# A change to a kernel

A Trainium2 kernel in raw Bass for eight cores. Each change is traced through the code before it is run; then its result is given, and at the end why.

## The inputs

From the reference program:

~~~python
D_MODEL = 2048
BATCH = 4
SEQ = 2048
DEPTH = 1
PLE_DIM = 256
EPS = 1e-6
NEG = -1e30
POOL_WIDTH = D_MODEL // 2
POOL_WINDOWS = (2, 4, 8, 16)
POOL_GROUPS = len(POOL_WINDOWS)
POOL_GROUP_DIM = POOL_WIDTH // POOL_GROUPS
HEAD_DIM = 128
N_HEADS = (D_MODEL // 2) // HEAD_DIM
N_KV_GROUPS = 2
HEADS_PER_GROUP = N_HEADS // N_KV_GROUPS
NSA_WIDTH = N_HEADS * HEAD_DIM
KV_WIDTH = N_KV_GROUPS * HEAD_DIM
N_BRANCH = 3
IN_WIDTH = POOL_WIDTH + NSA_WIDTH + 6 * KV_WIDTH + N_HEADS * N_BRANCH
ATTN_SCALE = HEAD_DIM ** -0.5
CMP_BLOCK = 32
CMP_STRIDE = 16
CMP_HIDDEN = 128
SEL_BLOCK = 64
N_SELECT = 16
SEL_QCHUNK = 32
WINDOW = 512
WIN_QBLOCK = 128
ROPE_THETA = 500000.0
ROPE_DIM = HEAD_DIM // 4
D_FF = -(-8 * D_MODEL // (3 * 256)) * 256
kernel_name = "hymba_pool_nsa_swiglu_ple"
def setup_inputs(seed: int = 0) -> dict:
    key = jax.random.key(seed)
    ks = jax.random.split(key, 24)
    f32 = jnp.float32
    L = DEPTH
    def nrm(k, shape, scale):
        return jax.random.normal(k, shape, f32) * scale
    def gain(k, shape):
        return 1.0 + 0.02 * jax.random.normal(k, shape, f32)
    return {
        'x': jax.random.normal(ks[0], (BATCH, SEQ, D_MODEL), f32),
        'p': jax.random.normal(ks[1], (DEPTH, BATCH, SEQ, PLE_DIM), f32),
        'in_norm_g': gain(ks[2], (L, D_MODEL)),
        'w_in': nrm(ks[3], (L, D_MODEL, IN_WIDTH), D_MODEL ** -0.5),
        'pool_w': nrm(ks[4], (L, POOL_GROUPS, POOL_GROUP_DIM, POOL_GROUP_DIM), POOL_GROUP_DIM ** -0.5),
        'pool_scale': gain(ks[5], (L, POOL_WIDTH)),
        'cmp_k_pe': nrm(ks[6], (L, CMP_BLOCK, HEAD_DIM), 0.02),
        'cmp_k_w1': nrm(ks[7], (L, CMP_BLOCK * HEAD_DIM, CMP_HIDDEN), (CMP_BLOCK * HEAD_DIM) ** -0.5),
        'cmp_k_w2': nrm(ks[8], (L, CMP_HIDDEN, HEAD_DIM), CMP_HIDDEN ** -0.5),
        'cmp_v_pe': nrm(ks[9], (L, CMP_BLOCK, HEAD_DIM), 0.02),
        'cmp_v_w1': nrm(ks[10], (L, CMP_BLOCK * HEAD_DIM, CMP_HIDDEN), (CMP_BLOCK * HEAD_DIM) ** -0.5),
        'cmp_v_w2': nrm(ks[11], (L, CMP_HIDDEN, HEAD_DIM), CMP_HIDDEN ** -0.5),
        'w_out': nrm(ks[12], (L, D_MODEL, D_MODEL), D_MODEL ** -0.5),
        'ffn_norm_g': gain(ks[13], (L, D_MODEL)),
        'w_gate': nrm(ks[14], (L, D_MODEL, D_FF), D_MODEL ** -0.5),
        'w_up': nrm(ks[15], (L, D_MODEL, D_FF), D_MODEL ** -0.5),
        'w_down': nrm(ks[16], (L, D_FF, D_MODEL), D_FF ** -0.5),
        'ple_norm_g': gain(ks[17], (L, D_MODEL)),
        'w_ple_gate': nrm(ks[18], (L, D_MODEL, D_MODEL), D_MODEL ** -0.5),
        'w_ple_proj': nrm(ks[19], (L, PLE_DIM, D_MODEL), PLE_DIM ** -0.5),
        'final_norm_g': gain(ks[20], (D_MODEL,)),
    }
~~~

## The kernel

This version passes the check below. Parts that the changes do not touch are left out, as marked.

~~~python
import numpy as np
from contextlib import ExitStack
import concourse.bass as bass
import concourse.mybir as mybir
from concourse.bass_utils import run_bass_kernel_spmd
F32 = mybir.dt.float32
BF16 = mybir.dt.bfloat16
AF = mybir.ActivationFunctionType
ALU = mybir.AluOpType
BIG = 1.0e30
SCALE = 128.0 ** -0.5
ARENA_BYTES = 212000
X_ORDER = [0, 1, 4, 6, 12, 2, 3, 5, 7, 13, 14, 15, 8, 9, 10, 11]
NQ_FF = [(0, 12), (12, 22), (22, 34), (34, 44)]
class Signal:
# ... lines 16 to 20 left out
    def up(self, point):
        self.n += 1
        self.counts[point] = self.n
        return self.sem, 1
    def landed(self, point):
        self.n += 16
        self.counts[point] = self.n
        return self.sem, 16
    def at(self, point):
        return self.sem, self.counts[point] if self.counted else 1
class Arena:
# ... lines 32 to 34 left out
    def view(self, off, shape, dtype=F32, parts=128):
        shape = list(shape)
        n = int(np.prod(shape))
        nb = n * (2 if dtype == BF16 else 4)
        assert off % 4 == 0 and nb % 4 == 0, (off, nb)
        assert off + nb <= self.nbytes, ("arena overflow", off, nb)
        ap = self.t[0:parts, off // 4:(off + nb) // 4]
        if dtype == BF16:
            ap = ap.bitcast(BF16)
        if len(shape) == 2:
            ap = ap.rearrange("p (a b) -> p a b", a=shape[0])
        elif len(shape) == 3:
            ap = ap.rearrange("p (a b c) -> p a b c", a=shape[0], b=shape[1])
        elif len(shape) == 4:
            ap = ap.rearrange("p (a b c d) -> p a b c d", a=shape[0], b=shape[1], c=shape[2])
        return ap
# ... lines 51 to 63 left out
def plan_projection():
    plan = []
# ... lines 66 to 73 left out
        before = tenant.get(b)
# ... lines 75 to 88 left out
    def step(new=None):
# ... lines 90 to 99 left out
    def proj(kind, lt, extra=()):
        b, before = bank((kind, lt))
# ... lines 102 to 178 left out
        b, before = bank((5, i))
# ... lines 180 to 187 left out
        proj(4, 2 * i + 1, first.pop(0) if i in (3, 5, 6) else [])
    kept = len(plan)
    while begun or moved:
# ... lines 191 to 197 stand in the diff
    for oi in range(16):
        ot = oi % 8
        ltq = 2 * ot + 1
        w0 = max(0, ltq - 4)
        ntot = ltq + 1 + (ltq + 1 - w0)
        at = {}
        if oi + 1 < 16:
            nxt = [("c0", oi + 1), ("c1", oi + 1), ("c1b", oi + 1)]
            if (oi + 1) % 8 >= 4:
                nxt += [("c2", oi + 1), ("c3", oi + 1)]
            for k, f in enumerate(nxt):
                at.setdefault((0, min(6, 3 + ot), min(6, 3 + ot), 8, ntot - 3)[k], []).append(f)
        n = 0
        for br in (1, 2):
            kts = list(range(0 if br == 1 else w0, ltq + 1))
            kts = [ltq] + kts[:-1] if len(kts) > 2 else kts
            for si, kt in enumerate(kts):
                steps.append((oi, br, kt, si, len(kts)))
                extra.append(at.get(n, []))
                n += 1
    fill = []
    waiting = []
    for gi in range(4):
        for q in range(4):
            for cc in range(2):
                n = (gi * 4 + q) * 2 + cc
# ... lines 224 to 228 left out
    plan = []
# ... lines 230 to 252 left out
    credit = 0.0
    loaded = False
    deferred = []
    nbank = 0
    for i in range(len(steps) + AHEAD):
        if i < len(steps):
            for f in extra[i]:
                if f[0] == "c0":
                    plan.append(f + (nbank,))
                    nbank += 1
                elif f[0] == "c3":
                    on7(f)
                else:
                    plan.append(f)
            plan.append(("A", i, nbank) + steps[i])
# ... lines 268 to 270 left out
        if credit >= 1.0 and len(fill) > 1:
            due = pour()
            credit -= 1.0
# ... lines 274 to 279 stand in the diff
            plan.append(("B", j) + steps[j])
            if si == nst - 1:
                plan.append(("ev", oi, br))
                if br == 2:
# ... lines 284 to 295 left out
    plan = []
# ... lines 297 to 423 left out
def emit(counts, counted):
# ... lines 425 to 431 left out
    wU_d = din("wU", [8, 128, 16 * 128])
# ... lines 433 to 442 left out
    wout_d = din("wout", [4, 128, 16 * 512])
# ... lines 444 to 459 left out
    A = Arena(nc, ARENA_BYTES)
    banks = st.enter_context(nc.psum_tensor("ps", [128, 4096], F32))[:].rearrange("p (b c) -> p b c", b=8)
    ps = [banks[:, i, :] for i in range(8)]
    psb = [p.bitcast(BF16) for p in ps]
    def signal(name):
        return Signal(st.enter_context(nc.semaphore(name)), counts.setdefault(name, {}), counted)
    def flat(ap):
        return ap.rearrange("p a b -> p (a b)")
    CONST_END = 26624
    CC = Carver(A, 0, CONST_END, "const")
    tri = CC.take([3, 128], BF16)
    ident = tri[:, 0, :]
    diag = tri[:, 1, :]
    upst = tri[:, 2, :]
    cvalid = CC.take([1024], BF16)
    Emat = CC.take([16, 128], BF16)
# ... lines 476 to 479 left out
    vb = CC.take([8])
# ... lines 481 to 497 left out
    PC = Carver(A, CONST_END, ARENA_BYTES, "persist")
    Q_OFF = PC.p
    qT = PC.take([2, 8, 4, 128], BF16)
    K_OFF = PC.p
    kall = PC.take([8, 2048], BF16)
    v1 = PC.take([4, 16, 132], BF16)
    YMIX_OFF = PC.p
# ... lines 505 to 509 left out
    SLOT = {"A": T0 + 65536, "B": YMIX_OFF + 16384, "C": Q_OFF}
    END0 = T0 + 65536 + 16384
# ... lines 512 to 531 left out
    kph = kall[:, 4:8].rearrange("p r (l n) -> p r l n", l=16)
    w1 = [A.view(YMIX_OFF + 8192 * i, [32, 128], BF16) for i in range(2)]
    x_, y_, z_ = (hid[:, i, 0:254] for i in range(3))
    wA, wB, wC = (A.view(SLOT[c], [16, 512], BF16) for c in "ABC")
    w_of = {0: wA, 1: wB, 2: wC, 3: wA, 4: wB}
    AC = Carver(A, K_OFF + 16384, K_OFF + 32768, "attn")
    negT = AC.take([4, 128], BF16)
    PTc = AC.take([4, 128], BF16)
    ocmp = [AC.take([4, 128]) for _ in range(2)]
    osel = AC.take([4, 128])
# ... lines 542 to 555 stand in the diff
    wo = [A.view(T0 + 16384 * (1 + q), [16, 512], BF16) for q in range(4)]
    hres = [A.view(CONST_END + m * 4096, [2, 512], F32) for m in range(16)]
    a2T = [A.view(T0 + 16384, [16, 512], BF16), A.view(T0 + 32768, [16, 512], BF16)]
    wgu = [A.view(T0, [16, 256], BF16), A.view(T0 + 8192, [16, 256], BF16),
           A.view(D_END, [16, 256], BF16), A.view(D_END + 8192, [16, 256], BF16)]
    hT = A.view(T0 + 49152, [12, 1024], BF16)
    wdn = [A.view(D_END + 16384, [12, 512], BF16), A.view(T0 + 49152 + 24576, [12, 512], BF16)]
    wdx = A.view(T0, [12, 512], BF16)
# ... lines 564 to 567 left out
    sqL = flat(diagr)
    GF = Carver(A, GF_OFF, GF_OFF + 8192, "gf")
    pT = GF.take([2, 1024], BF16)
    wpp = [GF.take([2, 512], BF16) for _ in range(2)] + [A.view(T0 + 49152 + 32768 + 2048 * i, [2, 512], BF16) for i in range(2)]
    sgt = [A.view(D_END + 28672 + 2048 * i, [512], F32) for i in range(2)]
    wpg = [A.view(D_END, [16, 512], BF16), A.view(T0, [16, 512], BF16),
           A.view(T0 + 49152, [16, 512], BF16), A.view(T0 + 49152 + 16384, [16, 512], BF16)]
    outt = [A.view(D_END + 16384 + 2048 * i, [512], F32) for i in range(6)] + [A.view(D_END + 2048 * i, [512], F32) for i in range(8)]
    og = A.view(T0, [16, 256], F32)
    bcS = A.view(T0 + 16384, [256], F32)
    bcZ = A.view(T0 + 16384 + 1024, [512], F32)
    l_gcol, l_tri, l_idf, l_cos, l_sin, l_invc, l_psc, l_vb, l_selb, l_cval, l_E = (
        signal("l_" + n) for n in "gcol tri idf cos sin invc psc vb selb cval E".split())
    l_xs = [signal(f"l_xs{i}") for i in range(4)]
    l_w = {(c, s): signal(f"l_w{c}{s}") for c in "ABC" for s in range(4)}
    l_pe = [signal(f"l_pe{i}") for i in range(2)]
    l_w1 = [signal(f"l_w1{i}") for i in range(2)]
    l_w2 = [signal(f"l_w2{i}") for i in range(2)]
# ... lines 586 to 591 stand in the diff
    l_gu = [signal(f"l_gu{i}") for i in range(4)]
    l_dn = [signal(f"l_dn{i}") for i in range(2)]
    l_dx = signal("l_dx")
    l_pg = [l_wo[q] for q in range(4)]
    l_pp = [l_wU[q] for q in range(4)]
    d_out = [l_h[k] for k in range(14)]
    d_og = [signal("d_og0"), l_h[14], signal("d_og2"), l_h[15], signal("d_og4"), l_cos]
    pe_grp, pe_tr, pe_st, pe_bc, pe_cb, pe_hid, pe_co = (signal("pe_" + n) for n in "grp tr st bc cb hid co".split())
    pe_s, pe_c1, pe_pv, pe_yt, pe_neg, pe_u, pe_yp = (signal("pe_" + n) for n in "s c1 pv yt neg u yp".split())
    pe_blk, pe_ns, pe_nb = (signal("pe_" + n) for n in "blk ns nb".split())
    a_sq, a_xg, a_ev, a_rt, a_bc, a_cb, a_hid, a_z, a_gate = (signal("a_" + n) for n in "sq xg ev rt bc cb hid z gate".split())
    a_exp, a_yp, a_sq2, a_ns, a_sg, a_gain, a_bcS = (signal("a_" + n) for n in "exp yp sq2 ns sg gain bcS".split())
    a_gz, a_bcZ, p_nz = signal("a_gz"), signal("a_bcZ"), signal("p_nz")
    v_xg, v_acc, v_st, v_rsc, v_dg, v_rt, v_rope, v_ev, v_co = (signal("v_" + n) for n in "xg acc st rsc dg rt rope ev co".split())
    v_rs, v_o1, v_o2, v_c1, v_top, v_sel, v_neg, v_yt, v_u, v_fin = (signal("v_" + n) for n in "rs o1 o2 c1 top sel neg yt u fin".split())
# ... lines 607 to 610 left out
    P2, end_yt, nbank = plan_attention()
# ... lines 612 to 617 left out
    def sync(s):
        def load_x(n):
            s.dma_start(out=flat(xs[n % 4]), in_=xin_d[n]).then_inc(*l_xs[n % 4].landed(n))
        s.dma_start(out=flat(gcol), in_=gcol_d).then_inc(*l_gcol.landed(0))
        for n in range(4):
            load_x(n)
        for step in P1:
# ... lines 625 to 630 left out
            elif step == ("consts", 0):
                s.dma_start(out=ident_f, in_=c_tri_d[:, 0:128]).then_inc(*l_idf.landed(0))
                s.dma_start(out=flat(cos2), in_=c_cos_d).then_inc(*l_cos.landed(0))
                s.dma_start(out=flat(sin2), in_=c_sin_d).then_inc(*l_sin.landed(0))
            elif step == ("consts", 1):
                s.dma_start(out=flat(invc), in_=c_invc_d).then_inc(*l_invc.landed(0))
                s.dma_start(out=pscale, in_=pscale_d).then_inc(*l_psc.landed(0))
                s.dma_start(out=vb, in_=c_vb_d).then_inc(*l_vb.landed(0))
                s.dma_start(out=flat(selbias), in_=c_selbias_d).then_inc(*l_selb.landed(0))
        def load_h(m):
            s.dma_start(out=flat(hres[m]), in_=xT_d[m]).then_inc(*l_h[m].landed("h"))
        score_of = {}
        value_of = {}
        for step in P2:
# ... lines 645 to 653 left out
        s.wait_ge(*pe_pv.at(value_of[0, 2]))
# ... lines 655 to 660 left out
        s.wait_ge(*pe_pv.at(value_of[1, 2]))
# ... lines 662 to 664 left out
        for step in P3:
# ... lines 666 to 671 left out
            elif step[0] == "nx" and step[5] is not None:
# ... lines 673 to 679 left out
                s.dma_start(out=out_d[m][:, t * 512 + c0:t * 512 + c1], in_=outt[b][:, 0:c1 - c0]).then_inc(*d_out[b].landed(("o", base + m)))
            elif step[0] == "tail":
                for gi, (m0, m1) in enumerate(GRP):
# ... lines 683 to 685 left out
                    s.dma_start(out=out_d[m0:m1, :, 768:1024].rearrange("m p t -> p m t"), in_=og[:, m0:m1]).then_inc(*d_og[gi].landed(("og", gi)))
# ... lines 687 to 691 left out
    def gpsimd(p):
        p.memset(ones_f, 1.0).then_inc(*p_one.up(0))
        p.memset(nstt[:, 7, :], 1e-6).then_inc(*p_one.up(1))
        def load_w(slot, key):
            w, src = {"A": wA, "B": wB, "C": wC}[slot], wB_d[key]
            for u in range(4):
                p.dma_start(out=flat(w[:, 4 * u:4 * u + 4, :]), in_=src[:, 2048 * u:2048 * (u + 1)]).then_inc(*l_w[slot, u].landed(key))
        load_w("A", 0)
        p.dma_start(out=flat(tri), in_=c_tri_d).then_inc(*l_tri.landed(0))
        p.memset(v1[:, :, :, 128:132], 1.0).then_inc(*p_v1.up(0))
# ... lines 702 to 706 left out
        for kv, (w1d, w2d, ped) in enumerate([(w1k_d, w2k_d, pek_d), (w1v_d, w2v_d, pev_d)]):
            p.dma_start(out=peT[kv], in_=ped).then_inc(*l_pe[kv].landed(0))
# ... lines 709 to 711 left out
            p.dma_start(out=flat(w1[kv]), in_=w1d).then_inc(*l_w1[kv].landed(0))
            p.dma_start(out=w2[kv], in_=w2d).then_inc(*l_w2[kv].landed(0))
        p.memset(vcmp1, 0.0).then_inc(*p_cmp.up("v"))
        p.memset(kcmpT, 0.0).then_inc(*p_cmp.up("k"))
        for g in range(2):
            p.wait_ge(*p_cmp.at("v"))
            p.dma_start(out=vcmp1[:, g, 129:161], in_=c_overlap_d).then_inc(*l_ovl[g].landed(0))
# ... lines 719 to 724 left out
        p.dma_start(out=cvalid, in_=c_cvalid_d).then_inc(*l_cval.landed(0))
        p.dma_start(out=flat(Emat), in_=c_E_d).then_inc(*l_E.landed(0))
        for step in P1:
            if step[0] == "hid" and step[2] == 1:
                kv = step[1]
                p.wait_ge(*a_hid.at((kv, 1)))
                p.tensor_tensor(out=y_, in0=y_, in1=x_, op=ALU.mult).then_inc(*p_y.up((kv, 0)))
                p.wait_ge(*p_y.at((kv, 0)))
                p.tensor_tensor(out=y_, in0=y_, in1=x_, op=ALU.add).then_inc(*p_y.up((kv, 1)))
            elif step[0] == "gelu":
                kv = step[1]
                p.wait_ge(*a_z.at(kv))
                for g in range(2):
                    p.tensor_tensor(out=geluT[:, 2 * kv + g, 0:127], in0=z_[:, 127 * g:127 * g + 127], in1=x_[:, 127 * g:127 * g + 127], op=ALU.mult).then_inc(*p_gelu.up((kv, g)))
        p.wait_ge(*p_gelu.at((1, 1)))
        p.dma_start(out=flat(wgates), in_=wG_d).then_inc(*l_wg.landed(0))
        p.wait_ge(*pe_hid.at(1))
# ... lines 742 to 750 stand in the diff
                n = step[1]
                gi, q, cc = n // 8, n // 2 % 4, n % 2
                cur = ubuf[n % 2]
                sh = 1
                k = 0
                while sh < 2 << gi:
# ... lines 757 to 762 left out
                    dst = sbuf2[k % 2]
                    p.tensor_tensor(out=dst[:, :, sh:144], in0=cur[:, :, sh:144], in1=cur[:, :, 0:144 - sh], op=ALU.add).then_inc(*p_u.up((n, k)))
                    cur = dst
# ... lines 766 to 774 stand in the diff
                p.wait_ge(*v_o1.at(oi))
                p.tensor_tensor(out=osel, in0=ocmp[oi % 2], in1=osel, op=ALU.add).then_inc(*p_oa.up(oi))
            elif step[0] == "ev":
                oi = step[1]
                p.wait_ge(*p_oa.at(oi))
                p.wait_ge(*v_o2.at(oi))
                if oi >= 2:
                    p.wait_ge(*pe_yt.at(oi - 2))
# ... lines 783 to 789 stand in the diff
            p.dma_start(out=flat(wgu[i]), in_=wg_d[g]).then_inc(*l_gu[i].landed(g))
# ... lines 791 to 796 stand in the diff
        for step in P3:
            if step[0] in ("o", "d", "f"):
                how = step[-1]
                if how is not None and how[1] not in ("first", "last"):
# ... lines 801 to 805 left out
                    if added is not None:
# ... lines 807 to 816 left out
            elif step[0] == "ldd":
# ... lines 818 to 820 left out
                p.dma_start(out=flat(wdn[k % 2]), in_=wd_d[fq * 4 + mq]).then_inc(*l_dn[k % 2].landed(k))
            elif step[0] == "ldx":
                p.wait_ge(*pe_blk.at(step[1] + 1))
                p.dma_start(out=flat(wdx), in_=wd_d[14]).then_inc(*l_dx.landed(0))
            elif step[0] == "pg":
                q, blk = step[1:]
                p.wait_ge(*pe_blk.at(blk + 1 if q == 0 else blk))
                p.dma_start(out=flat(wpp[q]), in_=wpp_d[q]).then_inc(*l_pp[q].landed("pp"))
                p.dma_start(out=flat(wpg[q]), in_=wpg_d[q]).then_inc(*l_pg[q].landed("pg"))
            elif step[0] == "nx" and step[2] == 0 and step[5] is not None and step[4] >= 16 - NPZ:
# ... lines 831 to 835 left out
                p.tensor_tensor(out=outt[b], in0=hres[m][:, 0, :], in1=bcZ, op=ALU.mult).then_inc(*p_nz.up(m))
            elif step[0] == "tail":
                p.wait_ge(*a_bcS.at(0))
                for m in range(NPG):
                    p.tensor_tensor(out=og[:, m], in0=hres[m][:, 1, 256:512], in1=bcS, op=ALU.mult).then_inc(*p_og.up(m))
    def scalar(a):
# ... lines 842 to 852 left out
        def evict(step):
# ... lines 854 to 857 left out
            if kind == 1:
                if lt == 0:
                    a.wait_ge(*p_v1.at(0))
                a.activation(out=v1[:, :, lt, 0:128], in_=p4, func=AF.Copy, scale=rsc[:, lt:lt + 1]).then_inc(*a_ev.up((kind, lt)))
            else:
                if nth >= 6:
                    a.wait_ge(*pe_tr.at(nth - 2))
                a.activation(out=staged(nth), in_=p4, func=AF.Copy, scale=rsc[:, lt:lt + 1]).then_inc(*a_ev.up((kind, lt)))
        for step in P1:
            if step[0] == "prep":
# ... lines 868 to 873 left out
                a.activation(out=xg[:, d, ch * 512:(ch + 1) * 512], in_=xs[n % 4][:, 1, :], func=AF.Copy, scale=gcol[:, 3, d:d + 1]).then_inc(*a_xg.up(n))
# ... lines 875 to 888 left out
            elif step[0] == "hid" and step[2] == 1:
# ... lines 890 to 895 left out
                a.activation(out=x_, in_=ps[7][:, 0:254], func=AF.Identity, bias=cbias[:, kv, 0:1]).then_inc(*a_hid.up((kv, 0)))
                a.wait_ge(*a_hid.at((kv, 0)))
                a.activation(out=y_, in_=x_, func=AF.Square, scale=0.044715 ** 0.5).then_inc(*a_hid.up((kv, 1)))
            elif step[0] == "gelu":
                kv = step[1]
                a.wait_ge(*p_y.at((kv, 1)))
                a.activation(out=z_, in_=y_, func=AF.Sigmoid, scale=1.5957691216057308).then_inc(*a_z.up(kv))
            elif step[0] == "gate":
# ... lines 904 to 906 left out
                a.activation(out=gsig[:, i, :], in_=ps[b][:, 0:24], func=AF.Sigmoid, scale=rsc[:, lt:lt + 1]).then_inc(*a_gate.up(i))
            elif step[0] == "c0":
                a.wait_ge(*pe_s.at(("c", 0)))
                a.activation(out=flat(PTc), in_=ps[7][:], func=AF.Exp, scale=SCALE).then_inc(*a_exp.up(("c", 0)))
        for step in P2:
            if step[0] == "eva":
                evict(step)
            elif step[0] == "c0":
                _, oi, k = step
                a.wait_ge(*pe_s.at(k))
                a.wait_ge(*pe_c1.at((oi - 1, 3)))
                a.activation(out=flat(PTc), in_=ps[k % 2][:], func=AF.Exp, scale=SCALE).then_inc(*a_exp.up(k))
            elif step[0] == "A":
# ... lines 920 to 937 stand in the diff
                a.wait_ge(*pe_yp.at(m))
                if m == 0:
                    a.wait_ge(*l_psc.at(0))
                for dch in range(2):
                    ch = gi * 2 + dch
                    a.activation(out=ymixT[:, ch, q * 256:(q + 1) * 256], in_=ps[6][:, dch * 256:(dch + 1) * 256], func=AF.Copy, scale=pscale[:, ch:ch + 1]).then_inc(*a_yp.up((m, dch)))
        def square(how, n, m, pc):
            if how is None:
# ... lines 946 to 960 left out
        for step in P3:
# ... lines 962 to 984 left out
            elif step[0] == "ns":
# ... lines 986 to 991 left out
                a.activation(out=nstt[:, k, 4:4 + nj], in_=ps[6][:, 0:nj], func=AF.Sqrt, scale=1.0 / 2048, bias=nstt[:, 7, 0:1]).then_inc(*a_ns.up(k))
            elif step[0] == "gain":
                m = step[1]
                a.activation(out=hres[m][:, 1, 256:512], in_=hres[m][:, 1, 256:512], func=AF.Copy, scale=gcol[:, 2, m:m + 1]).then_inc(*a_gain.up(m))
# ... lines 996 to 998 left out
            elif step[0] == "gain0":
                m = step[1]
                a.activation(out=hres[m][:, 0, :], in_=hres[m][:, 0, :], func=AF.Copy, scale=gcol[:, 2, m:m + 1]).then_inc(*a_gz.up(m))
            elif step[0] == "root":
                a.activation(out=nstt[:, 7, 4:5], in_=ones_f[:, 0:1], func=AF.Sqrt)
            elif step[0] == "tail":
                a.wait_ge(*pe_nb.at(6))
                a.activation(out=bcS, in_=ps[nb_last % 6][:, 0:256], func=AF.Copy).then_inc(*a_bcS.up(0))
                for gi, (m0, m1) in enumerate(GRP):
                    if gi % 2 == 0:
# ... lines 1009 to 1012 left out
                        a.dma_start(out=out_d[m0:m1, :, 768:1024].rearrange("m p t -> p m t"), in_=og[:, m0:m1]).then_inc(*d_og[gi].landed(("og", gi)))
# ... lines 1014 to 1017 left out
    def vector(v):
        def rotate(step):
# ... lines 1020 to 1032 left out
            v.scalar_tensor_tensor(out=t1, in0=src[:, :, 0:32], scalar=r1, in1=c2, op0=ALU.mult, op1=ALU.mult).then_inc(*v_rt.up((nth, 0)))
            v.scalar_tensor_tensor(out=t2[:, :, 0:16], in0=src[:, :, 16:32], scalar=r1, in1=sA, op0=ALU.mult, op1=ALU.mult).then_inc(*v_rt.up((nth, 1)))
            v.scalar_tensor_tensor(out=t2[:, :, 16:32], in0=src[:, :, 0:16], scalar=r1, in1=sB, op0=ALU.mult, op1=ALU.mult).then_inc(*v_rt.up((nth, 2)))
            v.wait_ge(*v_rt.at((nth, 2)))
            v.tensor_tensor(out=staged(nth)[:, 0:nh, 0:32], in0=t1, in1=t2, op=ALU.add).then_inc(*v_rope.up(nth))
        def keep(step):
# ... lines 1039 to 1044 left out
            elif kind == 2:
                v.tensor_copy(out=kall[:, 0:4, lt * 128:(lt + 1) * 128], in_=pin).then_inc(*v_ev.up(nth))
            else:
                v.tensor_copy(out=qT[:, kind - 3, lt // 2], in_=pin).then_inc(*v_ev.up(nth))
        for step in P1:
            if step[0] == "prep":
# ... lines 1051 to 1056 left out
                v.tensor_scalar(out=xg[:, d, ch * 512:(ch + 1) * 512], in0=xs[n % 4][:, 0, :], scalar1=gcol[:, 3, d:d + 1], scalar2=None, op0=ALU.mult).then_inc(*v_xg.up(n))
# ... lines 1058 to 1065 left out
            elif step[0] == "stat1":
                ch = step[1]
                v.wait_ge(*pe_st.at(ch))
                v.tensor_scalar(out=stt0[:, ch, 0:4], in0=ps[7][:, 0:4], scalar1=1.0 / 2048, scalar2=1e-6, op0=ALU.mult, op1=ALU.add).then_inc(*v_st.up(ch))
                v.wait_ge(*a_rt.at(ch))
                v.reciprocal(out=rsc[:, 4 * ch:4 * ch + 4], in_=stt0[:, ch, 4:8]).then_inc(*v_rsc.up(ch))
            elif step[0] == "diag":
# ... lines 1073 to 1078 left out
                for j in range(4):
                    v.tensor_scalar(out=diag0[:, j], in0=ident_f, scalar1=rsc[:, 4 * ch + j:4 * ch + j + 1], scalar2=None, op0=ALU.mult).then_inc(*v_dg.up((ch, j)))
# ... lines 1081 to 1092 left out
            elif step[0] == "gate" and step[1] == 7:
                v.wait_ge(*a_gate.at(7))
                v.reciprocal(out=flat(gsig), in_=flat(gsig)).then_inc(*v_rs.up("gates"))
            elif step[0] == "c1":
# ... lines 1097 to 1102 stand in the diff
            elif step[0] == "evb":
                keep(step)
            elif step[0] == "c1":
# ... lines 1106 to 1110 left out
            elif step[0] == "c2":
# ... lines 1112 to 1121 left out
                v.wait_ge(*v_top.at((oi, 2)))
                v.max(out=m16[ii][:, 8:16], in_=impw[ii]).then_inc(*v_top.up((oi, 3)))
                v.wait_ge(*v_top.at((oi, 3)))
# ... lines 1125 to 1130 stand in the diff
                    v.wait_ge(*p_neg.at(0))
                v.wait_ge(*pe_neg.at(oi))
                v.tensor_copy(out=negT[0:32, oi % 8 - 4], in_=psb[7][0:32, 512:640]).then_inc(*v_neg.up(oi))
            elif step[0] == "ev":
                oi, br = step[1:]
                bk = 2 * br
                v.wait_ge(*pe_pv.at(end_of[oi, br]))
                r_ = branch_scale(v, oi, br, [(0, 4, heads(bk, 129, 128, 129))])
                if oi:
                    v.wait_ge(*p_ob.at(oi - 1))
                weigh(v, osel if br == 1 else oloc, heads(bk, 129, 0, 128), r_[:, 1, :]).then_inc(*(v_o1 if br == 1 else v_o2).up(oi))
            elif step[0] == "yt":
                transposed(v, step[1])
            elif step[0] == "u1":
# ... lines 1145 to 1149 left out
                v.tensor_tensor(out=ubuf[n % 2], in0=ps6u, in1=rstdB[:, 2 * q:2 * q + 2, :], op=ALU.mult).then_inc(*v_u.up(n))
            elif step[0] == "fin":
# ... lines 1152 to 1158 left out
                if q == 0:
                    v.scalar_tensor_tensor(out=pl.rearrange("p (a b) -> p a b", a=2), in0=cur[:, :, 16:144], scalar=0.5 / (1 << gi), in1=ubuf[n % 2][:, :, 16:144], op0=ALU.mult, op1=ALU.subtract).then_inc(*v_fin.up((n, 0)))
                    if n == 0:
                        v.wait_ge(*l_invc.at(0))
                    v.tensor_tensor(out=ptmp, in0=cur[:, 0, 16:32], in1=invc[:, gi, :], op=ALU.mult).then_inc(*v_fin.up((n, 1)))
                    v.wait_ge(*v_fin.at((n, 1)))
                    v.tensor_tensor(out=pl[:, 0:16], in0=ptmp, in1=ubuf[n % 2][:, 0, 16:32], op=ALU.subtract).then_inc(*v_fin.up(n))
                else:
                    v.scalar_tensor_tensor(out=pl.rearrange("p (a b) -> p a b", a=2), in0=cur[:, :, 16:144], scalar=0.5 / (1 << gi), in1=ubuf[n % 2][:, :, 16:144], op0=ALU.mult, op1=ALU.subtract).then_inc(*v_fin.up(n))
        for step in P3:
# ... lines 1169 to 1176 left out
            elif step[0] == "g":
# ... lines 1178 to 1180 left out
                v.tensor_tensor(out=hT[:, ci, t * 512:(t + 1) * 512], in0=ps[(n + 1) % 6][:], in1=sgt[ss % 2], op=ALU.mult).then_inc(*v_mul.up(ss))
# ... lines 1182 to 1185 left out
            elif step[0] == "f":
# ... lines 1187 to 1191 left out
                v.tensor_tensor(out=g_, in0=ps[(n + 1) % 6][:, 0:c1 - c0], in1=g_, op=ALU.mult).then_inc(*v_fm.up((gs, 0)))
                v.wait_ge(*v_fm.at((gs, 0)))
                v.tensor_tensor(out=h, in0=g_, in1=h, op=ALU.add).then_inc(*v_add.up(n))
            elif step[0] == "ns":
# ... lines 1196 to 1202 left out
                for j in range(nj):
                    v.tensor_scalar(out=diagr[:, j], in0=ident_f, scalar1=nstt[:, k, 8 + j:9 + j], scalar2=None, op0=ALU.mult).then_inc(*v_nd.up((k, j)))
            elif step[0] == "nx":
# ... lines 1206 to 1221 left out
                v.scalar_tensor_tensor(out=dst, in0=hres[m][:, t, c0:c1], scalar=gcol[:, gi, m:m + 1], in1=ps[7][:, 0:c1 - c0], op0=ALU.mult, op1=ALU.mult).then_inc(*v_nx.up((k, m)))
            elif step[0] == "tail":
                v.wait_ge(*a_bcS.at(0))
                for m in range(NPG, 16):
                    v.scalar_tensor_tensor(out=og[:, m], in0=hres[m][:, 1, 256:512], scalar=gcol[:, 2, m:m + 1], in1=ps[nb_last % 6][:, 0:256], op0=ALU.mult, op1=ALU.mult).then_inc(*v_og.up(m))
# ... lines 1227 to 1230 left out
    def branch_scale(v, oi, br, dens):
# ... lines 1232 to 1235 left out
        for i, (h0, h1, ap) in enumerate(dens):
            over_gate = gsig[:, oi % 8, s0 + 3 * h0:s0 + 3 * h1 - 2:3]
            if h1 - h0 == 4:
                v.scalar_tensor_tensor(out=pairs(r_[:, 0, :]), in0=ap[:, :, :, 0], scalar=1e-30, in1=pairs(over_gate), op0=ALU.add, op1=ALU.mult).then_inc(*v_rs.up((oi, br, i)))
            else:
                v.scalar_tensor_tensor(out=r_[:, 0, h0:h1], in0=ap, scalar=1e-30, in1=over_gate, op0=ALU.add, op1=ALU.mult).then_inc(*v_rs.up((oi, br, i)))
        v.wait_ge(*v_rs.at((oi, br, len(dens) - 1)))
        v.reciprocal(out=r_[:, 1, :], in_=r_[:, 0, :]).then_inc(*v_rs.up((oi, br, "r")))
        v.wait_ge(*v_rs.at((oi, br, "r")))
# ... lines 1245 to 1277 left out
    def transposed(v, oi):
        g, ot = oi // 8, oi % 8
# ... lines 1280 to 1283 left out
    for step in P2:
        if step[0] in ("c1", "ev"):
# ... lines 1286 to 1289 left out
    for i, step in enumerate(P3):
        if step[0] in ("o", "d", "f"):
# ... lines 1292 to 1295 left out
    def tensor(t):
# ... lines 1297 to 1321 left out
        for step in P1:
# ... lines 1323 to 1413 left out
            elif step[0] == "c1":
                t.wait_ge(*a_exp.at(("c", 0)))
# ... lines 1416 to 1421 left out
        def bank_free(k):
            if k >= 2:
                t.wait_ge(*a_exp.at(k - 2))
# ... lines 1425 to 1446 left out
        for step in P2:
# ... lines 1448 to 1453 left out
            elif step[0] == "c1":
                oi = step[1]
                t.wait_ge(*a_exp.at(exp_no[oi]))
# ... lines 1457 to 1462 left out
            elif step[0] == "c3":
# ... lines 1464 to 1466 left out
                t.transpose(out=psb[7][0:32, 512:640], in_=selbf[oi % 2], identity=ident).then_inc(*pe_neg.up(oi))
            elif step[0] == "A":
                _, i, k, oi, br, kt, si, nst = step
# ... lines 1470 to 1476 stand in the diff
                    t.wait_ge(*v_ev.at(copy_no[3, 15]))
                    t.wait_ge(*a_ev.at((1, 15)))
                if chosen and si == 1:
                    t.wait_ge(*v_neg.at(oi))
# ... lines 1481 to 1496 stand in the diff
                    else:
                        bank_left(last_in[2])
                        bank_left(last_in[3])
                elif si == 0:
                    if oi < 15:
                        t.wait_ge(*v_c1.at(compressed_read(oi + 1)))
# ... lines 1503 to 1509 stand in the diff
                transposes(step[1])
            elif step[0] in ("u0", "u1"):
                n = step[1]
                gi, q, cc = n // 8, n // 2 % 4, n % 2
                c = gi * 2 + cc
                h = 8 if step[0] == "u1" else 0
# ... lines 1516 to 1524 stand in the diff
                m, before = step[1:]
                gi, q = m // 4, m % 4
# ... lines 1527 to 1530 left out
                for dch in range(2):
                    for cc in range(2):
                        mm = t.matmul(ps[6][:, dch * 256:(dch + 1) * 256], lhsT=poolw[:, gi, cc, dch * 128:(dch + 1) * 128], rhs=pooled[m % 2][:, cc, :], start=(cc == 0 and dch == 0), stop=(cc == 1), skip_group_check=True)
                mm.then_inc(*pe_yp.up(m))
        left = {}
        def block_bank(n):
# ... lines 1537 to 1546 left out
            elif n < 2:
                t.wait_ge(*a_exp.at(nbank - 2 + (n - nbank) % 2))
# ... lines 1549 to 1554 left out
        for step in P3:
# ... lines 1556 to 1558 left out
            elif step[0] == "o":
# ... lines 1560 to 1562 left out
                if q not in seen:
                    seen.add(q)
                    t.wait_ge(*l_wo[q].at("wo"))
# ... lines 1566 to 1572 left out
            elif step[0] == "g":
# ... lines 1574 to 1577 left out
                for w_, b in ((i, n), (i + 1, n + 1)):
# ... lines 1579 to 1582 left out
                    for dc in range(16):
                        if ("a", tt) not in seen:
                            t.wait_ge(*v_nx.at((tt, dc)))
# ... lines 1586 to 1607 left out
            elif step[0] == "f":
# ... lines 1609 to 1625 left out
                for dc in range(16):
                    if ("f", tt) not in seen:
                        t.wait_ge(*v_nx.at((2 + tt, dc)))
# ... lines 1629 to 1659 left out
    def compressed_scores(t, oi, b):
        g, ot = oi // 8, oi % 8
# ... lines 1662 to 1664 left out
    def compressed_values(t, oi):
        for r in range(4):
            b, c0 = cmp_at(oi, r)
            t.matmul(ps[b][:, c0:c0 + 161], lhsT=PTc[:, r, :], rhs=vcmp1[:, oi // 8, 0:161], start=(r in ((0, 3) if oi == 0 else (0, 2))), stop=True, skip_group_check=True).then_inc(*pe_c1.up((oi, r)))
# ... lines 1669 to 1673 left out
    for step in P1:
# ... lines 1675 to 1678 left out
            last_in[step[2]] = (5, step[1])
        elif step[0] == "evb" and step[3] == 1 and ("c1", 0) not in last_in:
            copied6 = step[4]
# ... lines 1682 to 1687 stand in the diff
    ss = None
    order = {}
    for step in P3:
# ... lines 1691 to 1694 left out
        if step[0] in ("o", "d", "f") and step[-1] is not None:
            pc = step[5]
            how = step[-1]
            for piece in ((2, 3) if pc == 1 else (pc,)):
                o = order.setdefault(piece, [None, None])
# ... lines 1700 to 1719 left out
def _consts(th):
# ... lines 1721 to 1746 left out
    for kt in range(16):
        E[2 * kt + k // 64, kt, k] = 30000.0
    ident = np.eye(128, dtype=f32)
    diag = (k[:, None] <= k[None, :]).astype(f32)
    upst = (k[:, None] > k[None, :]).astype(f32)
    vb = np.full((128, 8), 0.0 if th == 1 else -30000.0, f32)
# ... lines 1753 to 1767 left out
def _prep_shared(w_in, pool_w, pool_scale, cmp_k_pe, cmp_k_w1, cmp_k_w2, cmp_v_pe, cmp_v_w1, cmp_v_w2, w_out,
# ... lines 1769 to 1784 left out
    wo = np.concatenate([w_out[0][:, m * 128:(m + 1) * 128] for m in X_ORDER], 1)
# ... lines 1786 to 1832 left out
~~~

## The check

Each version is built for the chip and then run in the instruction-level simulator with its race detector on. The run must end, and the outputs must be finite and agree with the reference within bounds. A version can fail by a data race, a semaphore race, a deadlock, NaN or inf, wrong values, a read of memory that it has not written, or a refusal by the build. The simulator fills memory that was never written with NaN and refuses most reads of bytes that still belong to an earlier tile.

## Change 1, to the kernel above

~~~diff
--- before.py
+++ after.py
@@ -191,7 +191,11 @@
         step()
     return plan[:kept], plan[kept:]
 FRATE = 80.0 / 150.0
-AHEAD = 3
+AHEAD = 5
+def cut(step):
+    oi, br, kt, si, nst = step
+    ltq = 2 * (oi % 8) + 1
+    return 1 if kt == ltq else 2 if br == 2 and kt == ltq - 4 else 0
 def plan_attention():
     steps = []
     extra = []
@@ -274,6 +278,9 @@
         if len(fill) <= 1 and not loaded:
             plan.append(("wo",))
             loaded = True
+        j = i - 2
+        if 0 <= j < len(steps) and cut(steps[j]):
+            plan.append(("M", j, cut(steps[j])))
         j = i - AHEAD
         if j >= 0:
             oi, br, kt, si, nst = steps[j]
@@ -542,14 +549,14 @@
     oloc = AC.take([4, 128])
     obf = [AC.take([4, 128], BF16) for _ in range(2)]
     poolw = AC.take([4, 2, 256], BF16)
-    PT = [A.view(END0 + 1024 * i, [4, 128], BF16) for i in range(4)]
+    PT = [A.view(END0 + 1024 * i, [4, 128], BF16) for i in range(-4, 4)]
     HID_OFF = GF_OFF + 4608
     ubuf = [A.view(HID_OFF + 1152 * i, [2, 144]) for i in range(2)]
     wgates = A.view(HID_OFF + 2304, [16, 24], BF16)
     sbuf2 = [A.view(8192, [2, 144]), A.view(8192 + 1152, [2, 144])]
     ptmp = A.view(8192 + 2304, [16])
     pooled = [A.view(8192 + 2304 + 64, [2, 256], BF16), A.view(W2_OFF, [2, 256], BF16)]
-    Uc = [A.view(SLOT["A"] + 4096 * i, [16, 128], BF16) for i in range(4)]
+    Uc = [A.view(SLOT["A"] + 4096 * i, [16, 128], BF16) for i in range(3)]
     xg8 = xg.rearrange("p d (a b) -> p d a b", a=8)
     ps6u = ps[6][:, 0:288].rearrange("p (a b) -> p a b", a=2)
     D_END = CONST_END + 65536
@@ -586,6 +593,7 @@
     l_ovl = [signal(f"l_ovl{i}") for i in range(2)]
     l_wg, l_pw = signal("l_wg"), signal("l_pw")
     l_wU = [signal(f"l_wU{i}") for i in range(4)]
+    v_cut, v_line = signal("v_cut"), signal("v_line")
     l_wo = [signal(f"l_wo{i}") for i in range(4)]
     l_pT = signal("l_pT")
     l_h = [l_xs[m] if m < 4 else signal(f"l_h{m}") for m in range(16)]
@@ -742,9 +750,9 @@
         p.dma_start(out=poolw.rearrange("p a b c -> p (a b c)"), in_=poolw_d).then_inc(*l_pw.landed(0))
         p.memset(flat(negT), 0.0).then_inc(*p_neg.up(0))
         def load_u(c):
-            p.dma_start(out=flat(Uc[c % 4]), in_=wU_d[c]).then_inc(*l_wU[c % 4].landed(c))
+            p.dma_start(out=flat(Uc[c % 3]), in_=wU_d[c]).then_inc(*l_wU[c % 3].landed(c))
         p.wait_ge(*pe_grp.at((3, 15)))
-        for c in range(4):
+        for c in range(3):
             load_u(c)
         for step in P2:
             if step[0] == "u1":
@@ -766,9 +774,9 @@
                     sh *= 2
                     k += 1
                 c = gi * 2 + cc
-                if q == 3 and c < 4:
+                if q == 3 and c < 5:
                     p.wait_ge(*pe_u.at(n))
-                    load_u(c + 4)
+                    load_u(c + 3)
             elif step[0] == "ev" and step[2] == 1:
                 oi = step[1]
                 p.wait_ge(*v_c1.at(("o", oi)))
@@ -783,7 +791,7 @@
                 p.tensor_tensor(out=obf[oi % 2], in0=osel, in1=oloc, op=ALU.add).then_inc(*p_ob.up(oi))
             elif step[0] == "wo":
                 p.wait_ge(*pe_u.at(31))
-                for q in range(4):
+                for q in range(3):
                     p.dma_start(out=flat(wo[q]), in_=wout_d[q]).then_inc(*l_wo[q].landed("wo"))
         def load_gu(g):
             i = (g % 2) * 2
@@ -791,6 +799,8 @@
             p.dma_start(out=flat(wgu[i + 1]), in_=wu_d[g]).then_inc(*l_gu[i + 1].landed(g))
         p.wait_ge(*v_fin.at(31))
         p.wait_ge(*v_sel.at(15))
+        p.wait_ge(*pe_pv.at(max(exp_of)))
+        p.dma_start(out=flat(wo[3]), in_=wout_d[3]).then_inc(*l_wo[3].landed("wo"))
         p.dma_start(out=flat(pT), in_=pT_d).then_inc(*l_pT.landed(0))
         load_gu(0)
         added = None
@@ -920,18 +930,18 @@
                 _, i, k, oi, br, kt, si, nst = step
                 first = kt == 0 and not (br == 1 and oi % 8 >= 4)
                 a.wait_ge(*pe_s.at(k))
-                if i >= 4:
-                    a.wait_ge(*pe_pv.at(i - 4))
-                elif i == 0:
+                if i >= 8:
+                    a.wait_ge(*pe_pv.at(i - 8))
+                elif i == 4:
                     a.wait_ge(*pe_tr.at(45))
-                elif i == 2:
+                elif i == 6:
                     a.wait_ge(*v_rope.at(47))
                 if first:
                     if i < 2:
                         a.wait_ge(*l_vb.at(0))
-                    a.activation(out=PT[i % 4].rearrange("p r t -> p (r t)"), in_=ps[k % 2][:], func=AF.Exp, scale=SCALE, bias=vb[:, 0:1]).then_inc(*a_exp.up(k))
+                    a.activation(out=PT[i % 8].rearrange("p r t -> p (r t)"), in_=ps[k % 2][:], func=AF.Exp, scale=SCALE, bias=vb[:, 0:1]).then_inc(*a_exp.up(k))
                 else:
-                    a.activation(out=PT[i % 4].rearrange("p r t -> p (r t)"), in_=ps[k % 2][:], func=AF.Exp, scale=SCALE).then_inc(*a_exp.up(k))
+                    a.activation(out=PT[i % 8].rearrange("p r t -> p (r t)"), in_=ps[k % 2][:], func=AF.Exp, scale=SCALE).then_inc(*a_exp.up(k))
             elif step[0] == "yp":
                 m = step[1]
                 gi, q = m // 4, m % 4
@@ -1097,6 +1107,7 @@
                 scale_compressed(v, 0)
             elif step[0] == "c1b":
                 weigh_compressed(v, 0)
+        v.tensor_scalar(out=tri[:, 1:3, :], in0=tri[:, 1:3, :], scalar1=0.0, scalar2=3.0e38, op0=ALU.is_ge, op1=ALU.mult).then_inc(*v_line.up(0))
         for step in P2:
             if step[0] == "eva":
                 rotate(step)
@@ -1125,6 +1136,12 @@
                 v.tensor_scalar(out=m16[ii][:, 15:16], in0=m16[ii][:, 15:16], scalar1=-1.0e29, scalar2=None, op0=ALU.max).then_inc(*v_top.up((oi, 4)))
                 v.wait_ge(*v_top.at((oi, 4)))
                 v.tensor_scalar(out=selbf[ii], in0=impb[ii], scalar1=m16[ii][:, 15:16], scalar2=1.0, op0=ALU.is_ge, op1=ALU.subtract).then_inc(*v_sel.up(oi))
+            elif step[0] == "M":
+                i = step[1]
+                v.wait_ge(*a_exp.at(exp_of[i]))
+                v.wait_ge(*v_line.at(0))
+                m = tri[:, step[2], :]
+                v.tensor_tensor(out=PT[i % 8], in0=PT[i % 8], in1=m.unsqueeze(1).to_broadcast([128, 4, 128]), op=ALU.min).then_inc(*v_cut.up(i))
             elif step[0] == "c3":
                 oi = step[1]
                 if oi == 4:
@@ -1470,7 +1487,6 @@
                 g, ot = oi // 8, oi % 8
                 ltq = 2 * ot + 1
                 row = (0 if br == 1 else 2) + g
-                m = diag if kt == ltq else upst if br == 2 and kt == ltq - 4 else None
                 chosen = br == 1 and ot >= 4 and kt < ltq
                 if i == 0:
                     t.wait_ge(*v_ev.at(copy_no[2, 15]))
@@ -1481,16 +1497,17 @@
                     if oi == 4:
                         t.wait_ge(*l_E.at(0))
                 bank_free(k)
-                mm = t.matmul(ps[k % 2][:], lhsT=kall[:, row, kt * 128:(kt + 1) * 128], rhs=qT[:, g, ot].rearrange("p r t -> p (r t)"), start=True, stop=(m is None and not chosen))
+                mm = t.matmul(ps[k % 2][:], lhsT=kall[:, row, kt * 128:(kt + 1) * 128], rhs=qT[:, g, ot].rearrange("p r t -> p (r t)"), start=True, stop=not chosen)
                 if chosen:
-                    mm = t.matmul(ps[k % 2][:].rearrange("p (r t) -> p r t", r=4), lhsT=Emat[:, kt, :], rhs=negT[:, ot - 4].unsqueeze(1).to_broadcast([128, 4, 128]), start=False, stop=(m is None))
-                if m is not None:
-                    mm = t.matmul(ps[k % 2][:].rearrange("p (r t) -> p r t", r=4), lhsT=ident, rhs=m.unsqueeze(1).to_broadcast([128, 4, 128]), start=False, stop=True)
+                    mm = t.matmul(ps[k % 2][:].rearrange("p (r t) -> p r t", r=4), lhsT=Emat[:, kt, :], rhs=negT[:, ot - 4].unsqueeze(1).to_broadcast([128, 4, 128]), start=False, stop=True)
                 mm.then_inc(*pe_s.up(k))
             elif step[0] == "B":
                 _, i, oi, br, kt, si, nst = step
                 vk = (0 if br == 1 else 2) + oi // 8
-                t.wait_ge(*a_exp.at(exp_of[i]))
+                if i in masked:
+                    t.wait_ge(*v_cut.at(i))
+                else:
+                    t.wait_ge(*a_exp.at(exp_of[i]))
                 if si == 0 and br == 1:
                     if oi:
                         t.wait_ge(*v_o1.at(oi - 1))
@@ -1503,7 +1520,7 @@
                     else:
                         t.wait_ge(*v_o2.at(14))
                 for r in range(4):
-                    mm = t.matmul(ps[2 * br + r // 2][:, 129 * (r % 2):129 * (r % 2) + 129], lhsT=PT[i % 4][:, r, :], rhs=v1[:, vk, kt, 0:129], start=(si == 0 and r % 2 == 0), stop=(si == nst - 1), skip_group_check=True)
+                    mm = t.matmul(ps[2 * br + r // 2][:, 129 * (r % 2):129 * (r % 2) + 129], lhsT=PT[i % 8][:, r, :], rhs=v1[:, vk, kt, 0:129], start=(si == 0 and r % 2 == 0), stop=(si == nst - 1), skip_group_check=True)
                 mm.then_inc(*pe_pv.up(i))
             elif step[0] == "yt":
                 left7(step[2])
@@ -1516,9 +1533,9 @@
                 if h == 0:
                     left6(step[2])
                     if q == 0:
-                        t.wait_ge(*l_wU[c % 4].at(c))
+                        t.wait_ge(*l_wU[c % 3].at(c))
                 for dc in range(h, h + 8):
-                    mm = t.matmul(ps6u, lhsT=Uc[c % 4][:, dc, :], rhs=xg8[:, dc, 2 * q:2 * q + 2, 112:256], start=(dc == 0), stop=(dc == 15))
+                    mm = t.matmul(ps6u, lhsT=Uc[c % 3][:, dc, :], rhs=xg8[:, dc, 2 * q:2 * q + 2, 112:256], start=(dc == 0), stop=(dc == 15))
                 if h:
                     mm.then_inc(*pe_u.up(n))
             elif step[0] == "yp":
@@ -1682,6 +1699,7 @@
         elif step[0] == "c1":
             last_in["c1", 0] = copied6
     exp_of = {step[1]: step[2] for step in P2 if step[0] == "A"}
+    masked = {step[1] for step in P2 if step[0] == "M"}
     exp_no = {step[1]: step[2] for step in P2 if step[0] == "c0"}
     hidden = {}
     summed = {}
~~~

### Trace

1. Diff, hunk by hunk.
   - `AHEAD` 3 to 5, and `cut(step)` returns 1, 2 or 0.
   - `plan_attention` appends `("M", j, ...)` at `j = i - 2`.
   - `PT` grows to 8 tiles, from END0-4096 to END0+4096. `Uc` drops to 3 tiles of 4096 bytes in slot A.
   - New semaphores `v_cut`, `v_line`.
   - GpSimd: `load_u` uses modulo 3. `wo[3]` leaves the `("wo",)` step and loads after the last `pe_pv`.
   - ScalarE: the ring wait is `i - 8`, and the first-use waits move to i = 4 and i = 6.
   - VectorE: `tri[:, 1:3]` is rewritten as 0 or 3e38, and a new `M` step takes a min on `PT[i % 8]`.
   - TensorE: mask matmuls are removed, B waits `v_cut` for masked steps, and `PT` and `Uc` take new moduli.
   - `masked` is derived from P2.

2. PT memory. `SLOT["A"]` is T0+65536 and END0 is T0+81920, so slot A holds 16384 bytes. Three `Uc` tiles end at T0+77824 = END0-4096, exactly where `PT[0]` starts. `PT[4]` starts at END0, the old `PT[0]`; the waits on `pe_tr.at(45)` and `v_rope.at(47)` move to i = 4 and 6, the same bytes. Could `PT[0]` overwrite wA while projection weights are still read? A(0) on TensorE waits `v_ev.at(copy_no[3, 15])`, which lies after projection (3, 15), the last user of wA under `w_of`. ScalarE then waits `pe_s`. The order is carried.

3. `wo[3]` occupies T0+65536 to T0+81920, covering all of `Uc` and `PT[0..3]`. GpSimd waited `pe_u.at(31)` in the `wo` step and now `pe_pv.at(max(exp_of))`. Matmuls complete in program order according to the Trainium skill's TensorE page, so the last PV covers the earlier PT reads. ScalarE writes to PT precede their PV. This closes.

4. Uc ring. c = 0, 1, 2 go to slots 0, 1, 2. At n = 6 (c = 0, q = 3), `load_u(3)` refills slot 0 after `pe_u.at(6)`; c = 3 is first read at n = 9. At n = 14 (c = 2), `load_u(5)` refills slot 2. The last load is `load_u(7)`, at c = 4. `l_wU[0]` counts c = 0, 3, 6 as 16, 32, 48, each issued after TensorE consumed the previous. The ring holds.

5. M arithmetic. `tri[:, 1:3]` becomes (value >= 0) times 3e38, finite in bf16. The mask constants were additive; their final scaling is in left-out lines, and with an allowed entry of 0 and a negative forbidden one the result is 3e38 or 0. `min` then leaves the exponential or gives 0. Both inputs start at partition 0, so the quadrant rule is not engaged. The M instruction waits `a_exp` and `v_line`; B waits `v_cut.at(i)`, raised in queue order. Each B reads a PT that M or ScalarE finished.

6. PT reuse. A(i) waits `pe_pv(i - 8)`, and B(i - 8) is planned at iteration i - 3, before A(i). M(i - 2) follows A(i - 2) and precedes B(i - 2) at iteration i + 3. No cycle here.

7. AHEAD against the compressed steps. The list `at` is unchanged: c1 and c1b of `oi + 1` sit at n = `min(6, 3 + ot)` and are appended before `("A", i, ...)`; B(i - AHEAD) is appended after A. Step counts: oi = 0 has ltq = 1, so 2 + 2 = 4 steps, i = 0..3. oi = 1 has ltq = 3, so 4 + 4 = 8 steps, i = 4..11. The entries c1(2), c1b(2) sit at n = min(6, 4) = 4, so i = 8.
   - Before: B(3), the last PV of oi = 0 branch 2, comes at i = 3 + 3 = 6, with `("ev", 0, 2)` right behind. c1(2) at i = 8 comes later.
   - After: B(3) comes at i = 3 + 5 = 8, after the extras of iteration 8. The order is c1(2), c1b(2), A(8), M(6), B(3), ev(0, 2).
   So c1(2) now precedes the end of branch 2 of oi = 0.

8. Does c1(2) need that eviction? Branch 2 accumulates in `ps[2 * br + r // 2]`, banks 4 and 5. At si = 0 of branch 2, TensorE waits `v_c1.at(compressed_read(oi + 1))` when oi < 15, and `v_o2.at(14)` when oi = 15, where no c1(16) exists. This fits one reading: the compressed values of oi + 1 use banks 4 and 5 between branch 2 of oi - 1 and branch 2 of oi, and the wait on `v_o2(oi - 1)` travels through c1(oi + 1). The body of `cmp_at` and the waits of the TensorE c1 step (lines 1457 to 1462) are left out, but for oi = 1..14 no printed wait of branch 2 names the preceding eviction.

9. Following c1(2). TensorE must have `v_o2.at(0)` before writing banks 4 and 5. VectorE raises it in `("ev", 0, 2)`, after `pe_pv.at(end_of[0, 2])`, that is B(3). B(3) stands behind c1(2) in the TensorE program. TensorE therefore waits on VectorE, which waits on a PV that TensorE has not reached. VectorE itself has c1(2) ahead of ev(0, 2) in its queue, and c1(2) waits for compressed values TensorE never produces. The wait never ends on any schedule.

10. Could another place rescue the order? The printed loop handles `c0` and `c3` specially and appends every other entry at once, so `deferred` does not hold c1. Middle trip: oi = 4 has ot = 4 and c1 at n = 6, while the previous oi ends at n = 4; that is in order. oi = 8 (ot = 0, n = 3) and oi = 9 (n = 4) repeat the fault. For oi = 0 no earlier branch exists. Last trip: oi = 15 has no c1. The fault is first met at i = 8.

11. Were the TensorE wait absent, c1(2) with `start=True` would clear and overwrite the open sums of oi = 0 left by B(2), giving a race or wrong values. The unchanged c1 code had to order that write against VectorE's read of the same banks, so a wait is far more probable.

12. Weighing. The ring sizes, `wo[3]`, `Uc` and the min mask all close. The lookahead of 5 passes the c1 position of 4, placing the compressed matmuls ahead of the PV whose eviction they require. The expected first failure is a standstill between TensorE and VectorE early in attention; the remaining doubt is the unprinted wait.

Verdict before the run: it deadlocks (chance of passing: 7 in 100).

### Result

The version deadlocked.

~~~text
DeadlockException: Deadlock detected!
simulate(): machine quiescent with 5 timeline(s) still parked — deadlock:
  Core 0: DVE waits for PE, PE waits for DVE.
  Core 0: DVE is stuck at I-14032 (EventSemaphore, just before kernel.py:1256): pe_c1 (Sem178) is 8 and must be >= 12. PE I-2932 (Matmult, kernel.py:1685) would add 1, but comes 1 instruction after I-2931, where PE is stuck; 55 more instructions would add to it.
  Core 0: PE is stuck at I-2931 (EventSemaphore, just before kernel.py:1685): v_o2 (Sem217) is 0 and must be >= 1. DVE I-14044 (TensorTensor, kernel.py:1264) would add 1, but comes 12 instructions after I-14032, where DVE is stuck; 15 more instructions would add to it.
  Core 0: PL is stuck at I-127 (EventSemaphore, just before kernel.py:791): v_o2 (Sem217) is 0 and must be >= 1. DVE I-14044 (TensorTensor, kernel.py:1264) would add 1, but comes 12 instructions after I-14032, where DVE is stuck; 15 more instructions would add to it.
  Core 0: SP is stuck at I-933 (EventSemaphore, just before kernel.py:649): pe_s (Sem177) is 11 and must be >= 117. PE I-2937 (Matmult, kernel.py:1500) would add 1, but comes 6 instructions after I-2931, where PE is stuck; 220 more instructions would add to it.
  Core 0: ACT is stuck at I-11976 (EventSemaphore, just before kernel.py:944): pe_s (Sem177) is 11 and must be >= 12. PE I-2937 (Matmult, kernel.py:1500) would add 1, but comes 6 instructions after I-2931, where PE is stuck; 220 more instructions would add to it.
~~~

## Trying a fix

Steps 7 to 10 found it: `pe_c1` 8 lacks the four products of c1(2), and PE waits `v_o2` >= 1, from ev(0, 2) behind B(3). Every c1 from c1(2) on is needed at offset `AHEAD` or later; for oi = 8, with four steps, offset 5 lies in oi = 9.

~~~diff
--- before.py
+++ after.py
@@ -206,4 +206,7 @@
         ntot = ltq + 1 + (ltq + 1 - w0)
         at = {}
+        late = max(AHEAD, min(6, 3 + ot)) if oi else 3
+        if oi == 9:
+            at[AHEAD - 4] = [("c1", 9), ("c1b", 9)]
         if oi + 1 < 16:
             nxt = [("c0", oi + 1), ("c1", oi + 1), ("c1b", oi + 1)]
@@ -211,5 +214,7 @@
                 nxt += [("c2", oi + 1), ("c3", oi + 1)]
             for k, f in enumerate(nxt):
-                at.setdefault((0, min(6, 3 + ot), min(6, 3 + ot), 8, ntot - 3)[k], []).append(f)
+                if oi == 8 and k in (1, 2):
+                    continue
+                at.setdefault((AHEAD - 4 if oi == 9 else 0, late, late, 8, ntot - 3)[k], []).append(f)
         n = 0
         for br in (1, 2):
~~~

B of the preceding query tile ends at offset 4, so c1 at 5 or 6 follows its eviction and still precedes branch 2. c1(9) moves to offset 1 of oi = 9, before c0(10), which keeps the order of `PTc`; oi = 0 keeps offset 3. The new risks are the unprinted placement of fills and transposes under the longer lookahead, and a later race or wrong value in the masks that the standstill hid. Chance of passing: 77 in 100.

The patched version passed the check.

The run confirms that the new order ends, races nowhere and gives right values; a chip run was not made. The patch cures the fault: c1(2), c1(9) and c1(10), each with its c1b, are moved behind the evictions, and no wait is added or loosened. `AHEAD = 5` and the masks stay. It plans c1(2), c1(10) and c0(10) one step later than change 1 did, and c1(9) two steps later. The handling of oi = 8 was not tested alone.

## Why change 1 failed

The rule that decides, from the code and the message, is that an in-order queue cannot pass a wait whose increment depends on work behind it.

Before the change `AHEAD = 3` put the previous oi's last PV and its eviction at offset 2, while `min(6, 3 + ot)` never placed c1 before offset 3. That margin protected even the four-step blocks.

A chip executing these waits would hang too; not run.

The trace in hindsight. The verdict before the run was right. Step 7 decided it by recounting iteration 8 and step 9 closed the cycle; the message confirms both.

Step 7 is false in "A(8), M(6), B(3)": i = 6 is oi = 1, branch 1, kt = 1, while ltq = 3, so `cut` returns 0 and no M is planned there. That oi's masked steps are i = 4 and i = 8. The finding does not depend on it.

Steps 8, 9 and 11 inferred the compressed banks and the TensorE wait, whose lines are left out; the `v_o2` line in the message settles that wait. The repeats in step 10, at oi = 8 and 9, were not reached; the patched version moves both to offset 5, after the eviction at offset 4.

To carry over. When a software-pipelined plan's lookahead grows, recount the positions of every side step placed by a fixed offset, in the shortest blocks first, and check that each still follows the eviction its wait names.
